# A change to a kernel

A Trainium2 kernel in Tile. Each change is traced through the code before it is run; then its result is given, and at the end why.

## The inputs

From the reference program:

~~~python
D_MODEL = 1024
BATCH = 1
SEQ = 1024
DEPTH = 1
RET_HEADS = 4
RET_DK = 128
RET_DV = 256
RET_CHUNK = 128
SWA_HEADS = 8
SWA_KV_HEADS = 2
SWA_DH = 64
WINDOW = 128
D_FF = 4 * D_MODEL
EPS = 1e-6
RET_QK = RET_HEADS * RET_DK
RET_V = RET_HEADS * RET_DV
SWA_Q = SWA_HEADS * SWA_DH
SWA_KV = SWA_KV_HEADS * SWA_DH
IN_SPLITS = (RET_QK, RET_QK, RET_V, RET_V, SWA_Q, SWA_KV, SWA_KV, D_MODEL, D_MODEL)
D_IN = sum(IN_SPLITS)
SPLIT_IDX = tuple(int(i) for i in np.cumsum(IN_SPLITS)[:-1])
MIX_WIDTH = D_MODEL
POOL_WIDTH = MIX_WIDTH // 2
POOL_WINDOWS = (2, 4, 8, 16)
N_POOL_GROUPS = len(POOL_WINDOWS)
POOL_GROUP_WIDTH = POOL_WIDTH // N_POOL_GROUPS
ATTN_WIDTH = MIX_WIDTH - POOL_WIDTH
HEAD_DIM = 64
N_HEADS = ATTN_WIDTH // HEAD_DIM
IN_WIDTH = POOL_WIDTH + 3 * ATTN_WIDTH + N_HEADS
D_FF_2 = 4 * D_MODEL
BLOCK_Q = 128
LN_EPS = 1e-5
NEG_INF = -1e30
ALPHA = float((2.0 * DEPTH) ** 0.25)
BETA = float((8.0 * DEPTH) ** -0.25)
_drawn_inputs = setup_inputs
def setup_inputs(seed=0):
    out = dict(first_inputs(seed))
    for name, value in second_inputs(seed + 1).items():
        if name != "x":
            out[name + "_2"] = value
    return out
def setup_inputs(seed=0):
    import zlib
    import numpy as np
    out = dict(_drawn_inputs(seed))
    spreads = {}
    factors = {'post_mix_norm': 3.557,
     'pre_mlp_norm': 4.133,
     'post_mlp_norm': 4.521,
     'b_f_2': 4.328,
     'pool_scale_2': 3.191,
     'ln2_b_2': 2.667}
    for name, (base, spread) in spreads.items():
        noise = np.random.default_rng([zlib.crc32(name.encode()), seed]).standard_normal(out[name].shape)
        drawn = base * np.exp(spread * noise) if base else spread * noise
        out[name] = __import__('jax').numpy.asarray(drawn.astype(out[name].dtype))
    for name, factor in factors.items():
        out[name] = (out[name] * factor).astype(out[name].dtype)
    return out
~~~

## The kernel

This version passes the check below. Parts that the changes do not touch are left out, as marked.

~~~python
from contextlib import ExitStack
import numpy as np
import concourse.bass as bass
import concourse.tile as tile
from concourse import mybir
from concourse._compat import with_exitstack
F32 = mybir.dt.float32
R32 = mybir.dt.float32r
BF16 = mybir.dt.bfloat16
AF = mybir.ActivationFunctionType
ALU = mybir.AluOpType
T = 1024
D = 1024
EPS = 1e-6
LN_EPS = 1e-5
ALPHA = float(2.0 ** 0.25)
# ... lines 17 to 20 left out
BIG = 3.0e38
class Act:
    def __init__(self, pool, nk, tag, name):
        self.pool, self.nk, self.tag, self.name = pool, nk, tag, name
        self.t = {}
    def tile(self, part, th, kp):
        key = (part, th, kp)
        if key not in self.t:
            self.t[key] = self.pool.tile(
                [128, 2, 512], R32, tag=self.tag, name=f"{self.name}{part}{th}{kp}")
        return self.t[key]
    def rhs(self, part, k, th):
        return self.tile(part, th, k // 2)[:, k % 2, :]
    def lhs(self, part, k, t):
        return self.tile(part, t // 4, k // 2)[:, k % 2, (t % 4) * 128:(t % 4 + 1) * 128]
@with_exitstack
def body(ctx, tc, I, out, cfg):
    nc = tc.nc
    pool = lambda name, **kw: ctx.enter_context(tc.tile_pool(name=name, **kw))
    cp = pool("const", bufs=1)
    sp = pool("sb", bufs=1)
    pp = pool("ps", bufs=1, space=bass.MemoryType.PSUM)
    dp = pool("dr", bufs=1, space=bass.MemoryType.DRAM)
    B = cfg
    def big(tag, dt=F32, name="big", shape=(128, 1024)):
        return sp.tile(list(shape), dt, tag=tag, name=name, bufs=B[tag])
    def half(tag="e", dt=F32, name="half", shape=(128, 512)):
        return sp.tile(list(shape), dt, tag=tag, name=name, bufs=B[tag])
    def small(w=8, name="small"):
        return sp.tile([128, w], F32, tag="s", name=name, bufs=B["s"])
    def psum(tag, shape=(128, 512)):
        return pp.tile(list(shape), F32, tag=tag, name="ps_" + tag, bufs=B["ps" + tag])
    act = nc.scalar.activation
    tt = nc.vector.tensor_tensor
    stt = nc.vector.scalar_tensor_tensor
    ptt = nc.gpsimd.tensor_tensor
    dma = nc.sync.dma_start
    def copy(out, in_, scale=1.0):
        act(out, in_, AF.Copy, scale=scale)
    def load(src, n=1024, name="raw", tag="raw"):
        t = sp.tile([128, 1040 if tag == "raw" else 1024], F32, tag=tag, name=name, bufs=B[tag])
        dma(out=t[:, :n], in_=src)
        return t
    def split(dst_h, dst_l, src):
        copy(dst_h, src)
        tt(dst_l, src, dst_h.bitcast(F32), ALU.subtract)
    def weights(src, n=1024, tag="w"):
        raw = load(src, n)
        wd = 1040 if tag == "w" else 1024
        h = sp.tile([128, wd], R32, tag=tag, name="wh", bufs=B[tag])
        l = sp.tile([128, wd], R32, tag=tag, name="wl", bufs=B[tag])
# ... lines 72 to 101 stand in the diff
    upper = cp.tile([128, 128], F32, name="upper")
    vec = cp.tile([128, 128], F32, name="vec")
    junk = cp.tile([128, 512], BF16, name="junk")
    dma(out=vec, in_=I["vec"])
    NV = {}
    o = 0
    for nm, w in VEC:
        NV[nm] = vec[:, o:o + w]
        o += w
    mhalf = NV["mhalf"]
    hT = Act(sp, 8, "a", "hT")
    hT.pool = type("P", (), {"tile": lambda self, s, d, tag, name: sp.tile(s, d, tag=tag, name=name, bufs=B[tag])})()
# ... lines 114 to 122 stand in the diff
                g = NV["g_pre"][:, k:k + 1]
# ... lines 124 to 150 stand in the diff
    def ths(th):
        return slice(th * 512, (th + 1) * 512)
    def stack_q(dst):
        def ev(th, ps, scaled=True):
            q = half("e", name="q32")
            H = half("e", R32, name="qH")
            L = half("e", R32, name="qL")
            if scaled:
                tt(q, ps, Rbc[:, ths(th)], ALU.mult)
            else:
                copy(q, ps)
            split(H, L, q)
            for i in range(2):
                s = slice(i * 64, (i + 1) * 64)
                dma(out=dst[i][0:64, ths(th)].bitcast(F32), in_=H[s].bitcast(F32))
                dma(out=dst[i][64:128, ths(th)].bitcast(F32), in_=L[s].bitcast(F32))
        return ev
    def stack_k(dst_h, dst_l):
        def ev(th, ps, scaled=True):
            q = half("e", name="k32")
            H = half("e", R32, name="kH")
            L = half("e", R32, name="kL")
            if scaled:
                tt(q, ps, Rbc[:, ths(th)], ALU.mult)
            else:
                copy(q, ps)
            split(H, L, q)
            for i in range(2):
                s = slice(i * 64, (i + 1) * 64)
                for o in (0, 64):
# ... lines 181 to 239 stand in the diff
    ms_d = [dp.tile([128, T], F32, name=f"ms{m}") for m in range(8)]
    def gate(src, m, dst):
        def ev(th, ps):
# ... lines 243 to 256 stand in the diff
    nc.vector.tensor_scalar(nsink, NV["sinks"], -1.0, None, ALU.mult)
    wA = I["w_in_a"]
    kh = [big("a", R32, "kh") for _ in range(2)]
    kl = [big("a", R32, "kl") for _ in range(2)]
    VVs = [big("a", R32, "VV", (128, 8, 128)) for _ in range(2)]
    ev_k = stack_k(kh, kl)
# ... lines 263 to 266 left out
    def ev_v(th, ps):
        v = half("e", name="v32")
        tt(v, ps, Rbc[:, ths(th)], ALU.mult)
        pt = psum("x", (128, 4, 128))
        for j in range(4):
            nc.tensor.transpose(pt[:, j, :], v[:, j * 128:(j + 1) * 128], ident)
        for g in range(2):
            V = VVs[g][:, 4 * th:4 * th + 4, :]
            split(V[:, :, 0:64], V[:, :, 64:128], pt[:, :, g * 64:(g + 1) * 64])
    for th in range(2):
        unit_half(wk, hT, th, 8, 0, ev_k)
        unit_half(wv, hT, th, 8, 0, ev_v)
    def q_units(g):
        qs = [big("a", R32, "qs") for _ in range(4)]
# ... lines 281 to 297 stand in the diff
        z = load(zs_d[m], name="zs", tag="t")
        act(z[:, :1024], z[:, :1024], AF.Sigmoid)
        def ev(th, ps):
            y = half("e", name="ys")
            tt(y, ps, z[:, ths(th)], ALU.mult)
            dma(out=ms_d[m][:, ths(th)], in_=y)
        for th in range(2):
# ... lines 305 to 327 stand in the diff
            pt = psum("x", (128, 4, 128))
            ps = psum("x", (128, 4, 128))
            for j in range(4):
                c = slice((4 * gq + j) * 128, (4 * gq + j + 1) * 128)
                nc.tensor.transpose(pt[:, j, :], kT[:, c], ident)
            for j in range(4):
                c = slice((4 * gq + j) * 128, (4 * gq + j + 1) * 128)
                nc.tensor.matmul(ps[:, j, :], lhsT=kT[:, c], rhs=qT[:, c], start=True, stop=True)
            kd.append(half("pt", name="kd", shape=(128, 4, 128)))
            copy(kd[-1], pt, scale=NV["ret_kd"][:, h:h + 1])
# ... lines 338 to 354 stand in the diff
                else:
                    nc.vector.tensor_copy(s2, kv)
                s = s2
            st = small(8, "bn")
            mv = small(8, "mv")
            nc.vector.bn_stats(st[:, 0:6], o)
            nc.vector.bn_aggr(mv[:, 0:2], st[:, 0:6])
            tt(mv[:, 2:3], mv[:, 1:2], NV["ret_eps"][:, h:h + 1], ALU.add)
            rsqrt(mv[:, 3:4], mv[:, 2:3])
# ... lines 364 to 379 stand in the diff
        act(z[:, :1024], z[:, :1024], AF.Sigmoid)
        ys = load(ms_d[m], name="ysl", tag="t")
        def ev(th, ps):
            y = half("e", name="yr")
            tt(y, ps, z[:, ths(th)], ALU.mult)
            ptt(y, y, ys[:, ths(th)], ALU.add)
            split(mT.rhs(0, m, th), mT.rhs(1, m, th), y)
        unit_a(I["w_ret_out"][m], retT, ev)
    def out_rows(wsrc):
        return [weights(wsrc[k * 128:(k + 1) * 128, :], tag="t" if k < 3 else "a") for k in range(8)]
    def natural(a, ws, t, ks):
        res = []
        for hf in range(2):
            ps = psum("m")
            mm3(ps, [([a.lhs(0, k, t), a.lhs(1, k, t)], [p[:, ths(hf)] for p in w])
                     for k, w in zip(ks, ws)])
            res.append(ps)
        return res
# ... lines 398 to 403 left out
    def to_act(a, t, halves_of):
        th, o = t // 4, (t % 4) * 128
        for kp in range(4):
            pt = psum("x", (128, 2, 256))
            for kk in range(2):
                for j in range(2):
                    k = 2 * kp + kk
                    nc.tensor.transpose(pt[:, kk, j * 128:(j + 1) * 128],
                                        halves_of[j][k // 4][:, (k % 4) * 128:(k % 4 + 1) * 128], ident)
            split(a.tile(0, th, kp)[:, :, o:o + 256], a.tile(1, th, kp)[:, :, o:o + 256], pt)
    def gain(name):
        t = big("gain", name=name)
        dma(out=t, in_=I[name].partition_broadcast(128))
        return t
    x1_d = [dp.tile([128, D], F32, name=f"x1{t}") for t in range(8)]
    x2_d = [dp.tile([128, D], F32, name=f"x2{t}") for t in range(8)]
    ws = out_rows(I["w_out"])
    g1, g2 = gain("post_mix_norm"), gain("pre_mlp_norm")
    h2T = new_act(8, "h2T")
# ... lines 423 to 436 stand in the diff
        rs = mean_rsqrt(q, EPS)
# ... lines 438 to 447 stand in the diff
            def ev_of(k):
                def ev(th, ps):
                    rl = half("e", name="relu")
                    act(rl, ps, AF.Relu)
                    H, L = uT.rhs(0, k, th), uT.rhs(1, k, th)
                    act(H, rl, AF.Square)
# ... lines 454 to 456 left out
            if g == 0:
                wu = [weights(w_up[k]) for k in range(3)]
                for th in range(2):
                    for k in range(3):
                        unit_half(wu[k], a, th, 8, 0, ev_of(k))
                unit_a(w_up[3], a, ev_of(3))
            else:
                for k in range(4):
                    unit_a(w_up[4 * g + k], a, ev_of(k))
# ... lines 466 to 471 stand in the diff
                    for hf in range(2):
                        tt(acc[t][:, ths(hf)], ps[hf], acc[t][:, ths(hf)], ALU.add)
                if g == 7:
                    final(t, acc[t])
    def first1(t, ps):
        acc = big("a", name="acc")
        for hf in range(2):
            copy(acc[:, ths(hf)], ps[hf])
        return acc
    x2T = new_act(8, "x2T")
    pend = []
# ... lines 483 to 500 stand in the diff
        def ev(t, ps):
# ... lines 502 to 508 stand in the diff
        bp = half("h", name="lsb", shape=(128, 4, 64))
        y, mn, s, z = (ap[:, i, :] for i in range(4))
        q, pre = bp[:, 0, :], bp[:, 1, :]
        f = F.rearrange("p t h -> p (t h)")
        stt(y, f, -1.0, f, ALU.mult, ALU.max)
        act(y, y, AF.Exp, scale=-1.0)
# ... lines 515 to 527 left out
        ones = half("e", name="ones2", shape=(128, 128))
        nc.vector.memset(ones, 1.0)
        ps = psum("x")
        nc.tensor.matmul(ps[:, :64], lhsT=upper, rhs=mn, start=True, stop=False)
        nc.tensor.matmul(ps[:, :64], lhsT=ones, rhs=pre, start=False, stop=True)
        copy(y, ps[:, :64], scale=-8.0)
        ps2 = psum("x")
        nc.tensor.transpose(ps2[:64, :128], y, ident)
        row = half("h", name="crow_sb", shape=(128, 128))
# ... lines 537 to 552 stand in the diff
        split(pw[:, 0, :], pw[:, 1, :], raw[:, :128])
        u = big("t", name="u")
        unit_a(wA2[8 + g], x2T, lambda th, ps: copy(u[:, ths(th)], ps))
        win = 2 << g
        src = u
        for i in range(g + 1):
# ... lines 559 to 568 stand in the diff
            split(H, L, src[:, ths(th)])
            ps = psum("m")
            mm3(ps, [([pw[:, i, :] for i in range(2)], [H, L])])
# ... lines 572 to 657 stand in the diff
            nc.vector.bn_stats(st[:, 6 * hf:6 * hf + 6], zs[hf])
        mv = small(8, "lmv")
        nc.vector.bn_aggr(mv[:, 0:2], st[:, 0:12].rearrange("p (c s) -> p c s", s=6))
        nc.vector.tensor_scalar(mv[:, 2:3], mv[:, 1:2], LN_EPS, None, ALU.add)
        rsqrt(mv[:, 3:4], mv[:, 2:3])
        for hf in range(2):
            z = zs[hf]
# ... lines 665 to 690 stand in the diff
        for hf in range(2):
            stt(acc[:, ths(hf)], xr[:, ths(hf)], ALPHA, ps[hf], ALU.mult, ALU.add)
        return acc
    gb = []
    def final2(t, acc):
        if t == 0:
            gb.append(gain("ln2_g_2"))
            gb.append(gain("ln2_b_2"))
# ... lines 699 to 704 stand in the diff
def _pack_a(w):
    K, N = w.shape
    return np.ascontiguousarray(
        w.reshape(K // 128, 128, N // 128, 128).transpose(2, 1, 0, 3).reshape(N // 128, 128, K))
def _pack_b(w):
# ... lines 710 to 735 left out
def host_arrays(inp):
# ... lines 737 to 751 left out
    vg = []
# ... lines 753 to 792 left out
    I = {n: nc.dram_tensor(f"in_{n}_dram", a.shape, F32, kind="ExternalInput").ap() for n, a in arrays.items()}
# ... lines 794 to 803 left out
~~~

## The check

Each version is built for the chip and then run in the instruction-level simulator with its race detector on. The run must end, and the outputs must be finite and agree with the reference within bounds. A version can fail by a data race, a semaphore race, a deadlock, NaN or inf, wrong values, a read of memory that it has not written, or a refusal by the build. The simulator fills memory that was never written with NaN and refuses most reads of bytes that still belong to an earlier tile. Tile gives a tile its slot at its first write; tiles of one tag take their slots in the order in which the code first writes them, while other ready work may be reordered; a deadlock over slots is found when the kernel is built.

## Change 1, to the kernel above

~~~diff
--- before.py
+++ after.py
@@ -72,30 +72,60 @@
         split(h[:, :n], l[:, :n], raw[:, :n])
         return h, l
     PASSES = ((0, 0), (0, 1), (1, 0))
-    def mm3(ps, terms):
+    def mm3_steps(ps, terms):
         n = 3 * len(terms)
         i = 0
         for L, R in terms:
             for a, b in PASSES:
                 nc.tensor.matmul(ps, lhsT=L[a], rhs=R[b], start=i == 0, stop=i == n - 1)
                 i += 1
-    def unit_half(w, a, th, nk, off, evict):
+            yield 3
+    def run(steps):
+        for _ in steps:
+            pass
+    def mm3(ps, terms):
+        run(mm3_steps(ps, terms))
+    def half_steps(w, a, th, nk, off, evict):
         ps = psum("m")
-        mm3(ps, [([p[:, off + k * 128:off + (k + 1) * 128] for p in w],
-                  [a.rhs(0, k, th), a.rhs(1, k, th)]) for k in range(nk)])
+        yield from mm3_steps(ps, [([p[:, off + k * 128:off + (k + 1) * 128] for p in w],
+                                   [a.rhs(0, k, th), a.rhs(1, k, th)]) for k in range(nk)])
         evict(th, ps)
-    def unit_a(src, a, evict, nk=8):
+    def unit_half(*args):
+        run(half_steps(*args))
+    def a_steps(src, a, evict, nk=8):
         w = weights(src, nk * 128)
         for th in range(2):
-            unit_half(w, a, th, nk, 0, evict)
-    def unit_b(srcs, a, evict, n):
+            yield from half_steps(w, a, th, nk, 0, evict)
+    def unit_a(*args):
+        run(a_steps(*args))
+    def b_steps(srcs, a, evict, n):
         ws = [weights(s, 4 * n) for s in srcs]
         for t in range(8):
             ps = psum("m")
-            mm3(ps[:, :n], [([a.lhs(0, k, t), a.lhs(1, k, t)],
-                             [p[:, (k % 4) * n:(k % 4 + 1) * n] for p in ws[k // 4]])
-                            for k in range(8)])
+            yield from mm3_steps(ps[:, :n], [([a.lhs(0, k, t), a.lhs(1, k, t)],
+                                              [p[:, (k % 4) * n:(k % 4 + 1) * n] for p in ws[k // 4]])
+                                             for k in range(8)])
             evict(t, ps)
+    def unit_b(*args):
+        run(b_steps(*args))
+    class Filler:
+        def __init__(self):
+            self.q = []
+            self.credit = 0.0
+        def add(self, *steps):
+            self.q.extend(steps)
+        def __call__(self, n):
+            self.credit += n
+            while self.credit > 0 and self.q:
+                try:
+                    self.credit -= next(self.q[0])
+                except StopIteration:
+                    self.q.pop(0)
+            if not self.q:
+                self.credit = 0.0
+        def drain(self):
+            self(1 << 30)
+    fill = Filler()
     def rsqrt(dst, src):
         ptt(dst, src, mhalf[:, 0:1].to_broadcast(list(dst.shape)), ALU.pow)
     ident = cp.tile([128, 128], F32, name="ident")
@@ -114,9 +144,10 @@
     APOOL = hT.pool
     def new_act(nk, name):
         return Act(APOOL, nk, "a", name)
+    ssq = [big("a", name="ssq", shape=(128, 2, 512)) for _ in range(2)]
     def load_xT(th):
         for kp in range(4):
-            raw = load(I["xT"][th, kp], name="xTraw")
+            raw = load(I["xT"][th, kp], name="xTraw", tag="a")
             h, l = hT.tile(0, th, kp), hT.tile(1, th, kp)
             for j in range(2):
                 k = 2 * kp + j
@@ -124,27 +155,33 @@
                 s = raw[:, j * 512:(j + 1) * 512]
                 copy(h[:, j, :], s, scale=g)
                 stt(l[:, j, :], s, g, h[:, j, :].bitcast(F32), ALU.mult, ALU.subtract)
+            S = ssq[th].rearrange("p j t -> p (j t)")
+            if kp == 0:
+                act(S, raw, AF.Square)
+            else:
+                act(raw, raw, AF.Square)
+                ptt(S, S, raw, ALU.add)
     r = cp.tile([128, 8], F32, name="r")
-    ss = small(16, "ss")
     Rbc = big("gain", name="Rbc")
     def sumsq(dst, src_halves):
         for i, s in enumerate(src_halves):
             act(junk, s, AF.Square, accum_out=dst[:, i:i + 1])
     def load_r():
-        for t in range(8):
-            raw = load(I["x"][t * 128:(t + 1) * 128, :], name="xraw")
-            sumsq(ss[:, 2 * t:2 * t + 2], [raw[:, 0:512], raw[:, 512:1024]])
-        ms = small()
-        s2 = ss.rearrange("p (t h) -> p t h", h=2)
-        tt(ms, s2[:, :, 0], s2[:, :, 1], ALU.add)
-        nc.vector.tensor_scalar(ms, ms, 1.0 / D, EPS, ALU.mult, ALU.add)
-        rsqrt(r, ms)
         ones = half("e", name="ones", shape=(128, 128))
         nc.vector.memset(ones, 1.0)
         for th in range(2):
+            S = ssq[th]
+            tt(S[:, 0, :], S[:, 0, :], S[:, 1, :], ALU.add)
             ps = psum("x")
             for j in range(4):
-                dg = half("e", name="dg", shape=(128, 128))
+                nc.tensor.matmul(ps[:, j:j + 1], lhsT=S[:, 0, j * 128:(j + 1) * 128], rhs=ones[:, 0:1],
+                                 start=True, stop=True)
+            rt = r[:, 4 * th:4 * th + 4]
+            nc.vector.tensor_scalar(rt, ps[:, 0:4], 1.0 / D, EPS, ALU.mult, ALU.add)
+            rsqrt(rt, rt)
+            ps = psum("x")
+            for j in range(4):
+                dg = half("h", name="dg", shape=(128, 128))
                 nc.vector.tensor_scalar(dg, ident, r[:, 4 * th + j:4 * th + j + 1], None, ALU.mult)
                 nc.tensor.matmul(ps[:, j * 128:(j + 1) * 128], lhsT=ones, rhs=dg, start=True, stop=True)
             copy(Rbc[:, th * 512:(th + 1) * 512], ps)
@@ -181,59 +218,58 @@
                     dma(out=dst_h[i][o:o + 64, ths(th)].bitcast(F32), in_=H[s].bitcast(F32))
                     dma(out=dst_l[i][o:o + 64, ths(th)].bitcast(F32), in_=L[s].bitcast(F32))
         return ev
-    swa_d = [[dp.tile([128, T], F32, name=f"swa{p}{k}") for k in range(4)] for p in range(2)]
-    def store_heads(dst, o2, heads, cols):
+    swa_d = [[dp.tile([256, T], F32, name=f"swa{p}{g}") for g in range(2)] for p in range(2)]
+    def store_heads(dst, o2, cols):
         for p in range(2):
-            for j, hd in enumerate(heads):
-                dma(out=dst[p][hd // 2][(hd % 2) * 64:(hd % 2 + 1) * 64, cols],
-                    in_=o2[p * 64:(p + 1) * 64, j, :])
-    def swa_attention(g, qs, kh, kl, VV):
-        bias = big("gain", name="bias")
-        dma(out=bias, in_=I["swa_bias"][g])
+            dma(out=dst[p][:, cols].rearrange("(h d) i -> d h i", d=64), in_=o2[p * 64:(p + 1) * 64])
+    def swa_scores(g, n, bias, qs, kh, kl):
+        W = 256 if n else 128
+        j0 = (n - 1) * 128 if n else 0
         b3 = bias.rearrange("p (r j) -> p r j", r=4)
-        for n in range(8):
-            W = 256 if n else 128
-            j0 = (n - 1) * 128 if n else 0
-            p = big("t", name="p", shape=(128, 4, 256))
-            st = small(16, "st")
-            for rr in range(2):
-                ps = psum("x")
-                for j in range(2):
-                    q = qs[2 * rr + j][:, n * 128:(n + 1) * 128]
-                    o = ps[:, j * 256:j * 256 + W]
-                    nc.tensor.matmul(o, lhsT=q, rhs=kh[:, j0:j0 + W], start=True, stop=False)
-                    nc.tensor.matmul(o, lhsT=q, rhs=kl[:, j0:j0 + W], start=False, stop=True)
-                    h = 2 * rr + j
-                    nc.vector.tensor_tensor_reduce(
-                        out=p[:, h, :W], in0=o, in1=b3[:, h, 256 - W:], scale=-0.125,
-                        scalar=nsink[:, 4 * g + h:4 * g + h + 1], op0=ALU.add, op1=ALU.min,
-                        accum_out=st[:, h:h + 1])
+        p = big("t", name="p", shape=(128, 4, 256))
+        st = small(16, "st")
+        for rr in range(2):
+            ps = psum("x")
+            for j in range(2):
+                q = qs[2 * rr + j][:, n * 128:(n + 1) * 128]
+                o = ps[:, j * 256:j * 256 + W]
+                nc.tensor.matmul(o, lhsT=q, rhs=kh[:, j0:j0 + W], start=True, stop=False)
+                nc.tensor.matmul(o, lhsT=q, rhs=kl[:, j0:j0 + W], start=False, stop=True)
+                h = 2 * rr + j
+                nc.vector.tensor_tensor_reduce(
+                    out=p[:, h, :W], in0=o, in1=b3[:, h, 256 - W:], scale=-0.125,
+                    scalar=nsink[:, 4 * g + h:4 * g + h + 1], op0=ALU.add, op1=ALU.min,
+                    accum_out=st[:, h:h + 1])
+        for h in range(4):
+            act(p[:, h, :W], p[:, h, :W], AF.Exp, bias=st[:, h:h + 1], scale=-1.0,
+                accum_out=st[:, 4 + h:5 + h])
+        es = small(8, "es")
+        tt(es[:, 0:4], st[:, 0:4], nsink[:, 4 * g:4 * g + 4], ALU.subtract)
+        act(es[:, 0:4], es[:, 0:4], AF.Exp)
+        tt(es[:, 0:4], es[:, 0:4], st[:, 4:8], ALU.add)
+        nc.vector.reciprocal(es[:, 4:8], es[:, 0:4])
+        for h in range(4):
+            nc.vector.tensor_scalar(p[:, h, :W], p[:, h, :W], es[:, 4 + h:5 + h], None, ALU.mult)
+        return p, j0, W // 128
+    def swa_values(g, n, VV, p, j0, nb):
+        pts = []
+        for b in range(nb):
+            pt = psum("x")
             for h in range(4):
-                act(p[:, h, :W], p[:, h, :W], AF.Exp, bias=st[:, h:h + 1], scale=-1.0,
-                    accum_out=st[:, 4 + h:5 + h])
-            es = small(8, "es")
-            tt(es[:, 0:4], st[:, 0:4], nsink[:, 4 * g:4 * g + 4], ALU.subtract)
-            act(es[:, 0:4], es[:, 0:4], AF.Exp)
-            tt(es[:, 0:4], es[:, 0:4], st[:, 4:8], ALU.add)
-            nc.vector.reciprocal(es[:, 4:8], es[:, 0:4])
-            ptt(p[:, :, :W], p[:, :, :W],
-                es[:, 4:8].rearrange("p (h o) -> p h o", o=1).to_broadcast([128, 4, W]), ALU.mult)
-            nb = W // 128
-            o2 = psum("x")
-            i = 0
-            for b in range(nb):
-                pt = psum("x")
-                for h in range(4):
-                    nc.tensor.transpose(pt[:, h * 128:(h + 1) * 128], p[:, h, b * 128:(b + 1) * 128], ident)
-                H = half("pt", R32, name="PTh")
-                L = half("pt", R32, name="PTl")
-                split(H, L, pt)
-                v = VV[:, j0 // 128 + b, :]
-                nc.tensor.matmul(o2, lhsT=v, rhs=H, start=b == 0, stop=False)
-                nc.tensor.matmul(o2, lhsT=v, rhs=L, start=False, stop=b == nb - 1)
-            os = half("pt", name="os", shape=(128, 4, 128))
-            copy(os.rearrange("p r i -> p (r i)"), o2)
-            store_heads(swa_d, os, range(4 * g, 4 * g + 4), slice(n * 128, (n + 1) * 128))
+                nc.tensor.transpose(pt[:, h * 128:(h + 1) * 128], p[:, h, b * 128:(b + 1) * 128], ident)
+            H = half("pt", R32, name="PTh")
+            L = half("pt", R32, name="PTl")
+            split(H, L, pt)
+            pts.append((H, L))
+            fill(SC)
+        o2 = psum("x")
+        for b, (H, L) in enumerate(pts):
+            v = VV[:, j0 // 128 + b, :]
+            nc.tensor.matmul(o2, lhsT=v, rhs=H, start=b == 0, stop=False)
+            nc.tensor.matmul(o2, lhsT=v, rhs=L, start=False, stop=b == nb - 1)
+        os = half("pt", name="os", shape=(128, 4, 128))
+        copy(os.rearrange("p r i -> p (r i)"), o2)
+        store_heads([swa_d[p][g] for p in range(2)], os, slice(n * 128, (n + 1) * 128))
     nsink = cp.tile([128, 8], F32, name="nsink")
     zr_d = [dp.tile([128, T], F32, name=f"zr{m}") for m in range(8)]
     zs_d = [dp.tile([128, T], F32, name=f"zs{m}") for m in range(8)]
@@ -243,14 +279,40 @@
             z = half("e", name="z")
             tt(z, ps, Rbc[:, ths(th)], ALU.mult)
             dma(out=dst[m][:, ths(th)], in_=z)
-        unit_a(src, hT, ev)
-    def act_from_dram(a, k, tiles):
-        raws = [load(t, name="rel") for t in tiles]
-        s = raws[0][:, :1024]
-        if len(raws) == 2:
-            tt(s, s, raws[1][:, :1024], ALU.add)
+        return a_steps(src, hT, ev)
+    def act_from_dram(a, k, summands, tag="e"):
         for th in range(2):
-            split(a.rhs(0, k, th), a.rhs(1, k, th), s[:, ths(th)])
+            ts = []
+            for tiles in summands:
+                t = half(tag, name="rel")
+                o = 0
+                for x in tiles:
+                    n = x.shape[0]
+                    dma(out=t[o:o + n, :], in_=x[:, ths(th)])
+                    o += n
+                ts.append(t)
+            if len(ts) == 2:
+                tt(ts[0], ts[0], ts[1], ALU.add)
+            split(a.rhs(0, k, th), a.rhs(1, k, th), ts[0])
+    def head_qk(h):
+        qT = big("t", name="qT")
+        kT = big("t", name="kT")
+        for i, dst in enumerate((qT, kT)):
+            unit_a(wA[14 + 2 * h + i], hT,
+                   lambda th, ps: tt(dst[:, ths(th)], ps, Rbc[:, ths(th)], ALU.mult))
+        return qT, kT
+    def head_vg(h):
+        v = [big("t", name="v", shape=(128, 4, 256)) for _ in range(2)]
+        sg = [big("t", name="sg", shape=(128, 4, 256)) for _ in range(2)]
+        def ev_v(t, ps):
+            copy(v[t // 4][:, t % 4, :], ps[:, :256], scale=r[:, t:t + 1])
+        def ev_g(t, ps):
+            s = half("h", name="sig", shape=(128, 256))
+            act(s, ps[:, :256], AF.Sigmoid, scale=r[:, t:t + 1])
+            stt(sg[t // 4][:, t % 4, :], ps[:, :256], r[:, t:t + 1], s, ALU.mult, ALU.mult)
+        unit_b(I["w_in_b"][2 * h], hT, ev_v, 256)
+        unit_b(I["w_in_b"][2 * h + 1], hT, ev_g, 256)
+        return v, sg
     load_xT(0)
     dma(out=ident, in_=I["ident"])
     dma(out=upper, in_=I["upper"])
@@ -281,17 +343,46 @@
         for j in range(2):
             unit_a(wA[2 + 2 * g + j], hT, stack_q(qs[2 * j:2 * j + 2]))
         return qs
-    qs = q_units(0)
-    swa_attention(0, qs, kh[0], kl[0], VVs[0])
-    qs = q_units(1)
-    for m in range(4):
-        gate(wA[6 + m], m, zs_d)
-    swa_attention(1, qs, kh[1], kl[1], VVs[1])
-    for m in range(4, 8):
-        gate(wA[6 + m], m, zs_d)
+    def q_steps(g, qs):
+        for j in range(2):
+            yield from a_steps(wA[2 + 2 * g + j], hT, stack_q(qs[2 * j:2 * j + 2]))
+    def new_qs():
+        return [big("a", R32, "qs") for _ in range(4)]
+    qs = [new_qs(), None]
+    run(q_steps(0, qs[0]))
+    def swa_bias(g):
+        bias = big("gain", name="bias")
+        dma(out=bias, in_=I["swa_bias"][g])
+        return bias
+    items = [(g, n) for g in range(2) for n in range(8)]
+    bias = [swa_bias(0), None]
+    state = {}
+    def scores(i):
+        if i >= len(items):
+            return
+        g, n = items[i]
+        if bias[g] is None:
+            bias[g] = swa_bias(g)
+        state[i] = swa_scores(g, n, bias[g], qs[g], kh[g], kl[g])
+    scores(0)
+    qs[1] = new_qs()
+    fill.add(q_steps(1, qs[1]), *[gate(wA[6 + m], m, zs_d) for m in range(8)])
+    fill(18)
+    scores(1)
     swaT = new_act(4, "swaT")
-    for k in range(4):
-        act_from_dram(swaT, k, [swa_d[0][k], swa_d[1][k]])
+    def load_swa(g):
+        for k in range(2):
+            act_from_dram(swaT, 2 * g + k, [[swa_d[p][g][k * 128:(k + 1) * 128, :]] for p in range(2)])
+    for i, (g, n) in enumerate(items):
+        fill(SA)
+        scores(i + 2)
+        fill(SB)
+        swa_values(g, n, VVs[g], *state.pop(i))
+        if i == 10:
+            load_swa(0)
+    load_swa(1)
+    fill.drain()
+    qk0 = head_qk(0)
     for m in range(8):
         if m % 2 == 0:
             w = weights(I["w_swa_out"][m // 2])
@@ -305,23 +396,6 @@
             unit_half(w, swaT, th, 4, (m % 2) * 512, ev)
     retT = new_act(8, "retT")
     gamma = 1.0 - np.exp2(-5.0 - np.arange(RET_H))
-    def head_proj(h):
-        qT = big("t", name="qT")
-        kT = big("t", name="kT")
-        for i, dst in enumerate((qT, kT)):
-            unit_a(wA[14 + 2 * h + i], hT,
-                   lambda th, ps: tt(dst[:, ths(th)], ps, Rbc[:, ths(th)], ALU.mult))
-        v = [big("t", name="v", shape=(128, 4, 256)) for _ in range(2)]
-        sg = [big("t", name="sg", shape=(128, 4, 256)) for _ in range(2)]
-        def ev_v(t, ps):
-            copy(v[t // 4][:, t % 4, :], ps[:, :256], scale=r[:, t:t + 1])
-        def ev_g(t, ps):
-            s = half("h", name="sig", shape=(128, 256))
-            act(s, ps[:, :256], AF.Sigmoid, scale=r[:, t:t + 1])
-            stt(sg[t // 4][:, t % 4, :], ps[:, :256], r[:, t:t + 1], s, ALU.mult, ALU.mult)
-        unit_b(I["w_in_b"][2 * h], hT, ev_v, 256)
-        unit_b(I["w_in_b"][2 * h + 1], hT, ev_g, 256)
-        return qT, kT, v, sg
     def retention(h, qT, kT, v, sg):
         AT, kd = [], []
         for gq in range(2):
@@ -338,17 +412,27 @@
             AT.append(half("pt", name="AT", shape=(128, 4, 128)))
             stt(AT[-1], ps, NV["ret_w"][:, h:h + 1],
                 upper.rearrange("p (o i) -> p o i", o=1).to_broadcast([128, 4, 128]), ALU.mult, ALU.mult)
+        fill(RP)
         s = None
+        ys = {}
+        def finish(n):
+            pt = psum("x")[:, :256]
+            for j in range(2):
+                nc.tensor.transpose(pt[:, j * 128:(j + 1) * 128], ys[n][:, j * 128:(j + 1) * 128], ident)
+            H, L = (retT.tile(p, n // 4, h)[:, :, (n % 4) * 128:(n % 4 + 1) * 128] for p in range(2))
+            split(H, L, pt.rearrange("p (k i) -> p k i", k=2))
         for n in range(8):
             c = slice(n * 128, (n + 1) * 128)
             vn = v[n // 4][:, n % 4, :]
+            if n < 7:
+                kv = psum("x")[:, :256]
+                nc.tensor.matmul(kv, lhsT=kd[n // 4][:, n % 4, :], rhs=vn, start=True, stop=True)
             o = psum("x")[:, :256]
             nc.tensor.matmul(o, lhsT=AT[n // 4][:, n % 4, :], rhs=vn, start=True, stop=n == 0)
+            fill(RC)
             if n:
                 nc.tensor.matmul(o, lhsT=qT[:, c], rhs=s, start=False, stop=True)
             if n < 7:
-                kv = psum("x")[:, :256]
-                nc.tensor.matmul(kv, lhsT=kd[n // 4][:, n % 4, :], rhs=vn, start=True, stop=True)
                 s2 = half("h", name="state", shape=(128, 256))
                 if n:
                     stt(s2, s, float(gamma[h] ** 128), kv, ALU.mult, ALU.add)
@@ -364,16 +448,18 @@
             y = half("h", name="ret_y", shape=(128, 256))
             stt(y, o, mv[:, 0:1], sg[n // 4][:, n % 4, :], ALU.subtract, ALU.mult)
             copy(y, y, scale=mv[:, 3:4])
-            pt = psum("x")[:, :256]
-            for j in range(2):
-                nc.tensor.transpose(pt[:, j * 128:(j + 1) * 128], y[:, j * 128:(j + 1) * 128], ident)
-            H, L = (retT.tile(p, n // 4, h)[:, :, (n % 4) * 128:(n % 4 + 1) * 128] for p in range(2))
-            split(H, L, pt.rearrange("p (k i) -> p k i", k=2))
+            ys[n] = y
+            fill(RC)
+            if n:
+                finish(n - 1)
+        fill(RC)
+        finish(7)
     for h in range(RET_H):
-        hp = head_proj(h)
-        retention(h, *hp)
-        for m in (2 * h, 2 * h + 1):
-            gate(wA[22 + m], m, zr_d)
+        qk = head_qk(h) if h else qk0
+        vg = head_vg(h)
+        fill.add(*[gate(wA[22 + m], m, zr_d) for m in (2 * h, 2 * h + 1)])
+        retention(h, *qk, *vg)
+        fill.drain()
     mT = new_act(8, "mT")
     for m in range(8):
         z = load(zr_d[m], name="zr", tag="t")
@@ -423,14 +509,16 @@
     prev = []
     for t in range(8):
         ps = natural(mT, ws, t, range(8))
-        xr = load(I["x"][t * 128:(t + 1) * 128, :], name="xres")
+        if t in (3, 5, 7):
+            to_act(h2T, t - 3, prev[t - 3:t - 1])
+        xr = load(I["x"][t * 128:(t + 1) * 128, :], name="xres", tag="t")
         q = small()
         sumsq(q, ps)
         rs = mean_rsqrt(q, EPS)
         xs = [half("e" if t % 2 else "pt", name="x1") for _ in range(2)]
         for hf in range(2):
             stt(xs[hf], ps[hf], rs, g1[:, ths(hf)], ALU.mult, ALU.mult)
-            ptt(xs[hf], xs[hf], xr[:, ths(hf)], ALU.add)
+            (ptt if t < 6 else tt)(xs[hf], xs[hf], xr[:, ths(hf)], ALU.add)
             dma(out=x1_d[t][:, ths(hf)], in_=xs[hf])
         q = small()
         sumsq(q, xs)
@@ -438,10 +526,8 @@
         for hf in range(2):
             stt(xs[hf], xs[hf], rs, g2[:, ths(hf)], ALU.mult, ALU.mult)
         prev.append(xs)
-        if len(prev) == 2:
-            to_act(h2T, t - 1, prev)
-            prev = []
-    def mlp(a, w_up, w_dn, first, final):
+    to_act(h2T, 6, prev[6:8])
+    def mlp(a, w_up, w_dn, first, final, late=lambda t: None):
         acc = [None] * 8
         for g in range(8):
             uT = new_act(4, "uT")
@@ -466,6 +552,8 @@
             ws = [weights(w_dn[(4 * g + k) * 128:(4 * g + k + 1) * 128, :], tag="t" if k < 3 else "w") for k in range(4)]
             for t in range(8):
                 ps = natural(uT, ws, t, range(4))
+                if g == 7:
+                    late(t)
                 if g == 0:
                     acc[t] = first(t, ps)
                 else:
@@ -483,18 +571,21 @@
     def final1(t, acc):
         if t == 0:
             pend.append(gain("post_mlp_norm"))
-        xr = load(x1_d[t], name="x1r")
+        xr = load(x1_d[t], name="x1r", tag="t")
         hv = [acc[:, ths(0)], acc[:, ths(1)]]
         q = small()
         sumsq(q, hv)
         rs = mean_rsqrt(q, EPS)
         stt(acc, acc, rs, pend[0], ALU.mult, ALU.mult)
-        ptt(acc, acc, xr[:, :1024], ALU.add)
+        (ptt if t < 6 else tt)(acc, acc, xr[:, :1024], ALU.add)
         dma(out=x2_d[t], in_=acc)
         pend.append(hv)
-        if t % 2:
-            to_act(x2T, t - 1, pend[-2:])
-    mlp(h2T, I["w_up"], I["w_down"], first1, final1)
+        if t == 7:
+            to_act(x2T, 6, pend[7:9])
+    def late1(t):
+        if t in (3, 5, 7):
+            to_act(x2T, t - 3, pend[t - 2:t])
+    mlp(h2T, I["w_up"], I["w_down"], first1, final1, late1)
     VV = [[big("a", R32, "VV2", (128, 2, 4, 128)) for _ in range(4)] for _ in range(2)]
     F = cp.tile([128, 8, 8], F32, name="F")
     def unit_v(b):
@@ -502,7 +593,7 @@
             V = VV[b][t // 2][:, t % 2]
             split(V[:, :, 0:64], V[:, :, 64:128], ps[:, 0:256].rearrange("p (h d) -> p h d", h=4))
             tt(F[:, t, 4 * b:4 * b + 4], ps[:, 256:260], NV["b_f"][:, 4 * b:4 * b + 4], ALU.add)
-        unit_b(I["w_in2_b"][b], x2T, ev, 260)
+        return b_steps(I["w_in2_b"][b], x2T, ev, 260)
     crow_d = dp.tile([64, 128], F32, name="crow")
     def decay_sums():
         ap = half("h", name="lsa", shape=(128, 4, 64))
@@ -537,16 +628,12 @@
         copy(row[:64, :], ps2[:64, :128])
         dma(out=crow_d, in_=row[:64, :])
     wA2 = I["w_in2_a"]
-    def qk_pair(m):
-        qs = [big("a", R32, "qs2") for _ in range(2)]
-        kh = [big("a", R32, "kh2") for _ in range(2)]
-        kl = [big("a", R32, "kl2") for _ in range(2)]
+    def qk_steps(m, qs, kh, kl):
         eq, ek = stack_q(qs), stack_k(kh, kl)
-        unit_a(wA2[2 * m], x2T, lambda th, ps: eq(th, ps, False))
-        unit_a(wA2[2 * m + 1], x2T, lambda th, ps: ek(th, ps, False))
-        return qs, kh, kl
+        yield from a_steps(wA2[2 * m], x2T, lambda th, ps: eq(th, ps, False))
+        yield from a_steps(wA2[2 * m + 1], x2T, lambda th, ps: ek(th, ps, False))
     pool_d = [dp.tile([128, T], F32, name=f"pool{g}") for g in range(4)]
-    att_d = [[dp.tile([128, T], F32, name=f"att{p}{k}") for k in range(4)] for p in range(2)]
+    att_d = [[dp.tile([64, T], F32, name=f"att{p}{h}") for h in range(8)] for p in range(2)]
     def pool_unit(g):
         raw = load(I["pool_w"][g], 128)
         pw = half("h", R32, name="poolw", shape=(128, 2, 128))
@@ -559,10 +646,12 @@
             st = 1 << i
             dst = big("t", name="win")
             ptt(dst[:, st:], src[:, st:], src[:, :T - st], ALU.add)
-            nc.vector.tensor_copy(dst[:, :st], src[:, :st])
+            nc.gpsimd.tensor_copy(dst[:, :st], src[:, :st])
             src = dst
         tt(src[:, :16], src[:, :16], NV["pool_fix"][:, 16 * g:16 * g + 16], ALU.mult)
         stt(src, src, 1.0 / win, u, ALU.mult, ALU.subtract)
+        return src, pw
+    def pool_mix(g, src, pw):
         for th in range(2):
             H = half("e", R32, name="dh")
             L = half("e", R32, name="dl")
@@ -572,86 +661,140 @@
             o = half("e", name="po")
             copy(o, ps, scale=NV["pool_scale"][:, g:g + 1])
             dma(out=pool_d[g][:, ths(th)], in_=o)
-    cmask = [None, None]
-    def att_head(h, q, kh, kl):
+    def att_bias(h):
         cb = big("gain", name="cb", shape=(128, 8, 128))
         dma(out=cb, in_=crow_d.rearrange("(t h) j -> h t j", h=8)[h].partition_broadcast(128))
-        cbf = cb.rearrange("p t j -> p (t j)")
-        if cmask[0] is None:
-            idr = cp.tile([128, 128], R32, name="identr")
-            copy(idr, ident)
-            mr = cp.tile([128, 128], R32, name="maskr")
-            raw = load(I["causal"], 128)
-            copy(mr, raw[:, :128])
-            cmask[0], cmask[1] = idr, mr
-        for a in range(4):
-            ps_ = []
-            st = small(16, "st2")
-            for ii in range(2):
-                i = 2 * a + ii
-                W = (i + 1) * 128
-                p = big("t", name="p2")
-                qi = q[:, i * 128:(i + 1) * 128]
-                prev = BIG
-                for c0 in range(0, W, 512):
-                    cw = min(512, W - c0)
-                    s = psum("x")
-                    diag = c0 + cw == W
-                    nc.tensor.matmul(s[:, :cw], lhsT=qi, rhs=kh[:, c0:c0 + cw], start=True, stop=False)
-                    nc.tensor.matmul(s[:, :cw], lhsT=qi, rhs=kl[:, c0:c0 + cw], start=False, stop=not diag)
-                    if diag:
-                        nc.tensor.matmul(s[:, cw - 128:cw], lhsT=cmask[0], rhs=cmask[1], start=False, stop=True)
-                    nm = st[:, 4 * ii + c0 // 512:4 * ii + c0 // 512 + 1]
-                    nc.vector.tensor_tensor_reduce(
-                        out=p[:, c0:c0 + cw], in0=s[:, :cw], in1=cbf[:, c0:c0 + cw], scale=-0.125,
-                        scalar=prev, op0=ALU.add, op1=ALU.min, accum_out=nm)
-                    prev = nm
-                act(p[:, :W], p[:, :W], AF.Exp, bias=prev, scale=-1.0, accum_out=st[:, 8 + ii:9 + ii])
-                ps_.append(p)
-            nc.vector.reciprocal(st[:, 10:12], st[:, 8:10])
-            for ii in range(2):
-                W = (2 * a + ii + 1) * 128
-                ptt(ps_[ii][:, :W], ps_[ii][:, :W], st[:, 10 + ii:11 + ii].to_broadcast([128, W]), ALU.mult)
-            o2 = psum("x")
-            for jp in range(a + 1):
-                blocks = [(0, 0), (0, 1), (1, 0), (1, 1)] if jp < a else [(0, 0), (0, 1), (1, 1)]
-                pt = psum("x")
-                for s_, (jj, ii) in enumerate(blocks):
-                    j = 2 * jp + jj
-                    nc.tensor.transpose(pt[:, s_ * 128:(s_ + 1) * 128], ps_[ii][:, j * 128:(j + 1) * 128], ident)
-                n = len(blocks) * 128
-                H = half("pt", R32, name="PTh2")
-                L = half("pt", R32, name="PTl2")
-                split(H[:, :n], L[:, :n], pt[:, :n])
-                for jj in range(2):
-                    j = 2 * jp + jj
-                    v = VV[h // 4][j // 2][:, j % 2, h % 4, :]
-                    oc = o2[:, 0:256] if (jp < a or jj == 0) else o2[:, 128:256]
-                    pc = slice(jj * 256, min(jj * 256 + 256, n))
-                    for P_ in (H, L):
-                        nc.tensor.matmul(oc, lhsT=v, rhs=P_[:, pc], start=j == 0 and P_ is H,
-                                         stop=j == 2 * a + 1 and P_ is L)
-            os = half("pt", name="os2", shape=(128, 1, 256))
-            copy(os[:, 0, :], o2[:, :256])
-            store_heads(att_d, os, [h], slice(a * 256, (a + 1) * 256))
-    unit_v(0)
-    unit_v(1)
+        return cb.rearrange("p t j -> p (t j)")
+    def att_scores(a, cb, q, kh, kl):
+        ps_ = []
+        st = small(16, "st2")
+        for ii in range(2):
+            i = 2 * a + ii
+            W = (i + 1) * 128
+            p = big("t", name="p2")
+            qi = q[:, i * 128:(i + 1) * 128]
+            prev = BIG
+            for c0 in range(0, W, 512):
+                cw = min(512, W - c0)
+                s = psum("x")
+                diag = c0 + cw == W
+                nc.tensor.matmul(s[:, :cw], lhsT=qi, rhs=kh[:, c0:c0 + cw], start=True, stop=False)
+                nc.tensor.matmul(s[:, :cw], lhsT=qi, rhs=kl[:, c0:c0 + cw], start=False, stop=not diag)
+                if diag:
+                    nc.tensor.matmul(s[:, cw - 128:cw], lhsT=identr, rhs=maskr, start=False, stop=True)
+                nm = st[:, 4 * ii + c0 // 512:4 * ii + c0 // 512 + 1]
+                nc.vector.tensor_tensor_reduce(
+                    out=p[:, c0:c0 + cw], in0=s[:, :cw], in1=cb[:, c0:c0 + cw], scale=-0.125,
+                    scalar=prev, op0=ALU.add, op1=ALU.min, accum_out=nm)
+                prev = nm
+            act(p[:, :W], p[:, :W], AF.Exp, bias=prev, scale=-1.0, accum_out=st[:, 8 + ii:9 + ii])
+            ps_.append(p)
+        nc.vector.reciprocal(st[:, 10:12], st[:, 8:10])
+        for ii in range(2):
+            W = (2 * a + ii + 1) * 128
+            nc.vector.tensor_scalar(ps_[ii][:, :W], ps_[ii][:, :W], st[:, 10 + ii:11 + ii], None, ALU.mult)
+        return ps_
+    def att_values(h, a, ps_):
+        o2 = psum("x")
+        def pv(jp, n, H, L):
+            for jj in range(2):
+                j = 2 * jp + jj
+                v = VV[h // 4][j // 2][:, j % 2, h % 4, :]
+                oc = o2[:, 0:256] if (jp < a or jj == 0) else o2[:, 128:256]
+                pc = slice(jj * 256, min(jj * 256 + 256, n))
+                for P_ in (H, L):
+                    nc.tensor.matmul(oc, lhsT=v, rhs=P_[:, pc], start=j == 0 and P_ is H,
+                                     stop=j == 2 * a + 1 and P_ is L)
+        pend = None
+        for jp in range(a + 1):
+            blocks = [(0, 0), (0, 1), (1, 0), (1, 1)] if jp < a else [(0, 0), (0, 1), (1, 1)]
+            pt = psum("x")
+            for s_, (jj, ii) in enumerate(blocks):
+                j = 2 * jp + jj
+                nc.tensor.transpose(pt[:, s_ * 128:(s_ + 1) * 128], ps_[ii][:, j * 128:(j + 1) * 128], ident)
+            n = len(blocks) * 128
+            H = half("pt", R32, name="PTh2")
+            L = half("pt", R32, name="PTl2")
+            split(H[:, :n], L[:, :n], pt[:, :n])
+            fill(FB[h // 2])
+            if pend:
+                pv(*pend)
+            pend = (jp, n, H, L)
+        fill(FA[h // 2])
+        pv(*pend)
+        os = half("pt", name="os2", shape=(128, 1, 256))
+        copy(os[:, 0, :], o2[:, :256])
+        store_heads([att_d[p][h] for p in range(2)], os, slice(a * 256, (a + 1) * 256))
+    identr = cp.tile([128, 128], R32, name="identr")
+    copy(identr, ident)
+    maskr = cp.tile([128, 128], R32, name="maskr")
+    raw = load(I["causal"], 128)
+    copy(maskr, raw[:, :128])
+    def new_qk():
+        return tuple([big("a", R32, nm) for _ in range(2)] for nm in ("qs2", "kh2", "kl2"))
+    run(unit_v(0))
+    u0 = pool_unit(0)
+    u3 = pool_unit(3)
+    run(unit_v(1))
     decay_sums()
-    nxt = qk_pair(0)
-    extra = {0: [0], 1: [], 2: [], 3: [1, 2, 3]}
-    for m in range(4):
-        qs, kh, kl = nxt
-        for i in range(2):
-            att_head(2 * m + i, qs[i], kh[i], kl[i])
-        if m < 3:
-            nxt = qk_pair(m + 1)
-        for g in extra[m]:
-            pool_unit(g)
+    pool_mix(0, *u0)
+    u2 = pool_unit(2)
+    pool_mix(3, *u3)
+    u1 = pool_unit(1)
+    pool_mix(2, *u2)
+    qk = [new_qk()]
+    run(qk_steps(0, *qk[0]))
+    pool_mix(1, *u1)
     catT = new_act(8, "catT")
-    for k in range(4):
-        act_from_dram(catT, k, [pool_d[k]])
-    for k in range(4):
-        act_from_dram(catT, 4 + k, [att_d[0][k], att_d[1][k]])
+    part = []
+    rows2 = {}
+    def out_row(wsrc, k, tag):
+        return weights(wsrc[k * 128:(k + 1) * 128, :], tag=tag)
+    def part_steps():
+        for k in range(NP):
+            act_from_dram(catT, k, [[pool_d[k]]])
+        ws = [out_row(I["w_out_2"], k, "w") for k in range(NP)]
+        for t in range(8):
+            xr = load(x2_d[t], name="x2r")
+            part.append(big("a", name="part"))
+            for hf in range(2):
+                ps = psum("m")
+                yield from mm3_steps(ps, [([catT.lhs(0, k, t), catT.lhs(1, k, t)],
+                                           [p[:, ths(hf)] for p in ws[k]]) for k in range(NP)])
+                stt(part[t][:, ths(hf)], xr[:, ths(hf)], ALPHA, ps, ALU.mult, ALU.add)
+    def att_load(k):
+        act_from_dram(catT, 4 + k, [att_d[p][2 * k:2 * k + 2] for p in range(2)])
+    items = [(m, i, a) for m in range(4) for i in range(2) for a in AORD]
+    state = {}
+    cbs = {}
+    def scores(n):
+        if n >= len(items):
+            return
+        m, i, a = items[n]
+        h = 2 * m + i
+        if h not in cbs:
+            cbs[h] = att_bias(h)
+        qs, kh, kl = qk[m]
+        state[n] = att_scores(a, cbs[h], qs[i], kh[i], kl[i])
+    scores(0)
+    scores(1)
+    for n, (m, i, a) in enumerate(items):
+        if n % 8 == 0:
+            if m < 3:
+                qk.append(new_qk())
+                fill.add(qk_steps(m + 1, *qk[m + 1]))
+            if m == 3:
+                fill.add(part_steps())
+                att_load(0)
+                att_load(1)
+        if n == 27:
+            att_load(2)
+        fill(FA[m])
+        scores(n + 2)
+        fill(FA[m])
+        att_values(2 * m + i, a, state.pop(n))
+    att_load(3)
+    fill.drain()
     def layer_norm(zs, g, b, full=None):
         st = small(16, "lst")
         for hf in range(2):
@@ -665,26 +808,27 @@
             nc.vector.tensor_scalar(z, z, mv[:, 0:1], mv[:, 3:4], ALU.subtract, ALU.mult)
             ptt(z, z, g[:, ths(hf)], ALU.mult)
             ptt(z, z, b[:, ths(hf)], ALU.add)
-    ws = out_rows(I["w_out_2"])
+    for k in range(NP, 4):
+        act_from_dram(catT, k, [[pool_d[k]]])
+    ws = [out_row(I["w_out_2"], k, "t" if k < 7 else "a") for k in range(NP, 8)]
     lg, lb = gain("ln1_g_2"), gain("ln1_b_2")
     x3T = new_act(8, "x3T")
     accs = []
     prev = []
     for t in range(8):
-        ps = natural(catT, ws, t, range(8))
-        xr = load(x2_d[t], name="x2r")
+        ps = natural(catT, ws, t, range(NP, 8))
+        if t in (3, 5, 7):
+            to_act(x3T, t - 3, prev[t - 3:t - 1])
         zs = [half("e" if t % 2 else "pt", name="z1") for _ in range(2)]
         for hf in range(2):
-            stt(zs[hf], xr[:, ths(hf)], ALPHA, ps[hf], ALU.mult, ALU.add)
+            tt(zs[hf], ps[hf], part[t][:, ths(hf)], ALU.add)
         layer_norm(zs, lg, lb)
         x3 = dp.tile([128, D], F32, name=f"x3{t}")
         for hf in range(2):
             dma(out=x3[:, ths(hf)], in_=zs[hf])
         accs.append(x3)
         prev.append(zs)
-        if len(prev) == 2:
-            to_act(x3T, t - 1, prev)
-            prev = []
+    to_act(x3T, 6, prev[6:8])
     def first2(t, ps):
         acc = big("a", name="acc2")
         xr = load(accs[t], name="x3r")
@@ -699,6 +843,12 @@
         layer_norm([acc[:, ths(0)], acc[:, ths(1)]], *gb)
         dma(out=out[t * 128:(t + 1) * 128, :], in_=acc)
     mlp(x3T, I["w_mlp1"], I["w_mlp2"], first2, final2)
+AORD = (3, 2, 1, 0)
+NP = 3
+FA = (2.2, 2.2, 2.2, 3.2)
+FB = FA
+SA, SB, SC = 8, 6, 8
+RP, RC = 12, 4.5
 VEC = [("g_pre", 8), ("sinks", 8), ("b_f", 8), ("pool_scale", 4), ("ret_w", 4), ("ret_kd", 4),
        ("ret_eps", 4), ("mhalf", 1), ("pool_fix", 64)]
 CFG = {"a": 32, "t": 7, "e": 4, "pt": 4, "h": 4, "raw": 2, "w": 6, "gain": 2, "s": 20, "psm": 4, "psx": 4}
~~~

### Trace

1. Hunks in order.
 - Matmul helpers become generators, with a `Filler` that spends matmul credit from a queue (tags `w`, `raw`, PSUM `m`).
 - `load_xT` loads `xTraw` under tag `a` and builds `ssq` (two `a` tiles). `load_r` sums it by matmul into PSUM `x`; `dg` moves to `h`.
 - `swa_d` becomes [256, T]; scores and values are split; a DVE scale replaces the GpSimd one.
 - `gate` returns steps; `act_from_dram` takes halves in `e`; `head_qk`/`head_vg` are split.
 - The window-attention loop runs two scores ahead, with filler.
 - Retention delays its transposes by one chunk.
 - The `w_out` loop and the MLP tail delay `to_act`; residual loads move to tag `t`.
 - Second attention: scores/values split, filled `qk_steps`, early `part` of the output projection, `out_row` with chosen tags.
 - Constants `AORD, NP, FA, FB, SA, SB, SC, RP, RC`. `CFG` is context, unchanged: a 32, t 7, e 4, pt 4, h 4, w 6, gain 2.

2. `load_r`. `lhsT=S[:, 0, j*128:(j+1)*128]`, `rhs=ones[:, 0:1]` puts the token sums in column j. Four `start=True` matmuls share one bank. The Trainium skill's PSUM page says `first_mm` clears bits, not data, and each group here is a single matmul, so earlier columns survive. `ssq[th]` is written at `kp == 0` by `act(S, raw, AF.Square)` before any add. Tag `a`: 16 hT + 2 ssq + 8 raws = 26 first writes, and 6 more for kh, kl, VVs make 32; later ones reuse the raws. Closed.

3. Window attention. Is `qs[1]` complete before `scores(8)`, called at i = 6? The need is 4 halves × 24 = 96 matmuls. Credit by then: 18 + (8+6+8) + 5·(8+6+16) + 8 = 198. Since 198 > 96, the last evict has been issued. Three `p` tiles are live of 7 `t`. Four PT tiles fill `pt`; `os` waits only for the `o2` matmuls, which precede it. `swaT` k 0 and 1 are loaded at i = 10, after the g = 0 stores. Row order j·64+d matches the former k = hd // 2 layout. Closed.

4. Retention. `pt` holds two kd and two AT, exactly 4; the gate filler uses only `e`, `w`, `raw`, `m`. `h` holds s and y of two chunks, exactly 4. At n = 2 the state takes s0's slot, whose last readers are the n = 1 matmul and the n = 1 `stt`; y2 takes y0's, released by `finish(0)` at n = 1. Tag `a`: hT 16 + retT 16 = 32. Closed.

5. `w_out` loop. Tag `t` has rows k < 3, that is 6 tiles, plus one `xres` = 7. At t = 3 `prev[0:2]` is transposed after `natural(3)` has finished with the mT tiles of th 0, so 18 + 8 `a` tiles fit. `xs` of t = 4 reuses the `pt` slots of t = 0, read at t = 3. Closed.

6. `late1`: `pend[0]` is the gain, so t = 3 takes `pend[1:3]` = chunks 0 and 1, t = 5 takes chunks 2 and 3, t = 7 takes 4 and 5, and `final1` takes `pend[7:9]`. Tag `t`: 6 down-weight tiles + `x1r` = 7. Closed.

7. Second attention. Is `qk[1]` written before `scores(8)`, which `scores(n + 2)` issues at n = 6? `AORD` is 3, 2, 1, 0, and each item gives 2.2 × (2 + (a+1) + 1): 15.4, 13.2, 11, 8.8. Through n = 5 that is 48.4 + 15.4 + 13.2 = 77; the first `fill(FA[m])` of n = 6 makes 79.2. The filler takes 3 per step, so 27 steps have run. `qk_steps` has 32 steps, and the last evict needs a 33rd `next`. After 27, Q is evicted for both halves and K for th 0 only.

8. `scores(8)` is item (1, 0, 3): i = 6, W = 896, second pass c0 = 512, reading `kh[:, 512:896]`. The only writer of those columns is the th 1 evict, `dma(out=dst_h[i][o:o + 64, ths(th)]...)`, issued later in the code. The read therefore precedes the write in program order, and it gets unwritten bytes or an old tile's. This is a fault, met when the kernel is run.

9. Tag `a` here: x2T 16 + VV 8 + 6 + 2 = 32, so K1's four tiles wait for head 0 and head 1 scores. Those are `scores(0..7)`, issued by n = 5 without needing those tiles. No cycle. At m = 3, VV[1] 4 + qk 6 + catT 16 + part 8 = 34 in all, but qk[3]'s first three go after `scores(27)`, and x2T and VV[0] are gone. Closed.

10. Last projection: `ws = [out_row(I["w_out_2"], k, "t" if k < 7 else "a") for k in range(NP, 8)]` with `NP = 3`. Rows 3, 4, 5 and 6 take tag `t`; row 7 takes `a`. `weights` allocates both `h` and `l` with `tag=tag`, so four rows make 8 tiles. `CFG` gives `t` 7 slots.

11. Can one of the first seven be freed early? `natural(catT, ws, t, range(NP, 8))` reads every row for each t from 0 to 7, so a row is released only after `natural(7)`. First writes go h3, l3, h4, l4, h5, l5, h6 into slots 1 to 7; l6 is eighth. `natural(0)` needs l6: pass (0, 1) takes `R[1]` of k = 6 inside the accumulation over k = 3..7. So `natural(0)` waits for l6, l6 waits for a slot, and the slot waits for `natural(7)`, whose own term k = 6 also reads l6. Reordering cannot help, because all eight naturals read l6. The earlier `t` tiles (`p2`, `win`) release normally but add no slot. The loops in steps 5 and 6 kept to k < 3, that is 6 tiles, so those stayed within 7.

12. Remaining: the tail `to_act(x3T, 6, prev[6:8])` mirrors step 5, and its indices are right. Decay sums lie partly in left-out lines, so the `h` count there stays open; it does not change the verdict.

13. Two faults stand. The slot cycle over `t` (8 live tiles, 7 slots) holds on every schedule and is found when the kernel is built. The early read of `kh` in step 8 would show only in a run, so it comes second. The forecast is a deadlock over tag `t` at build.

Verdict before the run: it deadlocks (chance of passing: 2 in 100).

### Result

The version deadlocked.

~~~text
DeadlockException: Deadlock detected!
Tile ln2_g_2_20206 (needed by I-20207, InstDMACopy from kernel.py::502) is waiting for a slot of tag 'gain' of pool 'sb' (bufs=2); all of that tag's slots are held by ln1_b_2_15672, ln1_g_2_15670.
Tile ps_m_15778 (needed by I-15779, InstMatmult from kernel.py::80) is waiting for a slot of tag 'm' of pool 'ps' (bufs=4); all of that tag's slots are held by ps_m_15674, ps_m_15690, ps_m_15726, ps_m_15742.
Tile wl_15661 (needed by I-15663, InstTensorTensor from kernel.py::66) is waiting for a slot of tag 't' of pool 'sb' (bufs=7); all of that tag's slots are held by wh_15642, wh_15648, wh_15654, wh_15660, wl_15643, wl_15649, wl_15655.
Tile raw_16490 (needed by I-16491, InstDMACopy from kernel.py::62) is waiting for a slot of tag 'raw' (without tag= or offset=, a tile's tag is its name) of pool 'sb' (bufs=2); all of that tag's slots are held by raw_15658, raw_16424.
Tile wh_16426 (needed by I-16428, InstActivation from kernel.py::59) is waiting for a slot of tag 'w' of pool 'sb' (bufs=6); all of that tag's slots are held by wh_16220, wh_16226, wh_16232, wl_16221, wl_16227, wl_16233.
If the tiles on a line above must be live at the same time, raise bufs= for their tag or give some of them another tag.
  line 951, in kernel: nc = program(arrays)
  line 945, in program: with tile.TileContext(nc) as tc:
~~~

## Trying a fix

Steps 10 and 11 found this: the `t` line's `wl_15661` is the eighth row tile, and seven row tiles hold `bufs=7`. Row 6 must leave `t`; `a` has room. Step 8's early `kh` read also needs its cure: queued projections must finish before `scores(n + 2)` opens the next pair.

~~~diff
--- before.py
+++ after.py
@@ -788,4 +788,6 @@
                 att_load(0)
                 att_load(1)
+        if m < 3 and n % 8 == 6:
+            fill.drain()
         if n == 27:
             att_load(2)
@@ -811,5 +813,5 @@
     for k in range(NP, 4):
         act_from_dram(catT, k, [[pool_d[k]]])
-    ws = [out_row(I["w_out_2"], k, "t" if k < 7 else "a") for k in range(NP, 8)]
+    ws = [out_row(I["w_out_2"], k, "t" if k < 6 else "a") for k in range(NP, 8)]
     lg, lb = gain("ln1_g_2"), gain("ln1_b_2")
     x3T = new_act(8, "x3T")
~~~

Rows 3 to 5 now hold 6 of 7 `t` slots. Tag `a` holds catT 16, part 8 and four row tiles, 28 of 32; x3T starts after `natural(3)` frees eight catT tiles. The drain at n = 6, 14 and 22 evicts K th 1 before the next pair's scores, and follows `scores(7)`, so K1's slots come free. Left-out lines and value bounds remain the main risk; both edits leave the arithmetic alone. Chance of passing: 84 in 100.

The patched version passed the check.

The run confirms that the build now orders every tile and that the outputs agree with the reference; the patched version was not run on a chip. The patch cures the `t` cycle. The drain was not tested alone, so the run does not prove it necessary. It leaves the filler queue empty for the rest of items 6 and 7 of each of the first three pairs. The count of `a` tiles above is too high, and eight is not what `natural(3)` frees: the four catT tiles of k = 0 and 1 are last read in `part_steps`, so 12 catT tiles stay for the naturals, and `natural(3)` is the last reader of six of them. The total of 28 is therefore an upper bound, and the fit in 32 still holds. The window loop still orders `qs[1]` by credit alone, with margin.

## Why change 1 failed

A tile needs a free slot of its tag, as the message states, and a slot comes free only after the last use of the tile in it. Before the change these rows went through `out_rows`, which put only k < 3 in `t`: three `weights` pairs, six tiles in seven slots. The new condition `k < 7` was combined with a range that starts at `NP = 3`, so it selected four pairs.

On a chip. The build stops while the instructions are being ordered, so no program exists and nothing reaches a chip.

The trace in hindsight. The forecast was right, and step 11 decided it.

Step 9 is true in "qk[3]'s first three go after `scores(27)`": `AORD` gives each head four items, so head 6 ends at item 27, and its `qs`, `kh` and `kl` are one tile of each pair, three tiles; "34 in all" is the true sum, and 34 − 3 = 31 fits 32.

Step 8's early read of `kh` was never reached by a run, because the build stopped first; in the patched version `fill.drain()` at n = 6, 14 and 22 puts the th 1 evict ahead of it. The `h` count of step 12 rests on left-out lines; the patched version built with it unchanged.

To carry over. When a change moves tiles between tags, count those that are live together, two per `weights` call, against `bufs`. If they exceed it, check whether the use that would free a slot itself waits, directly or through others, for the tile that has none.
